# A change to a kernel

A Trainium2 kernel in raw Bass. Each change is traced through the code before it is run; then its result is given, and at the end why.

## The inputs

From the reference program:

~~~python
D_MODEL = 1024
BATCH = 1
SEQ = 256
DEPTH = 2
GRID_W = 64
CTX_LEN = 256
HEAD_DIM = 64
MIX_WIDTH = D_MODEL
N_MIX_HEADS = MIX_WIDTH // HEAD_DIM
N_DIR = 2
RET_HEADS = N_MIX_HEADS // 4
RET_WIDTH = RET_HEADS * HEAD_DIM
RET_CHUNK = 128
GDN_HEADS = N_MIX_HEADS // 4
GDN_WIDTH = GDN_HEADS * HEAD_DIM
GDN_CHUNK = 64
GDN_CONV = 5
SWA_HEADS = N_MIX_HEADS - RET_HEADS - GDN_HEADS
SWA_KV_HEADS = SWA_HEADS // 4
SWA_GROUP = SWA_HEADS // SWA_KV_HEADS
SWA_WIDTH = SWA_HEADS * HEAD_DIM
SWA_KV_WIDTH = SWA_KV_HEADS * HEAD_DIM
WINDOW = 128
ATTN_BLOCK = 128
ROPE_BASE = 10000.0
RET_COLS = 4 * RET_WIDTH
GDN_COLS = 4 * GDN_WIDTH + 2 * N_DIR * GDN_HEADS
SWA_COLS = SWA_WIDTH + 2 * SWA_KV_WIDTH
IN_COLS = RET_COLS + GDN_COLS + SWA_COLS
DENSE_FF = 2816
N_EXPERTS = 8
TOP_K = 2
EXPERT_FF = 3584
MOE_BLOCK = 128
N_DENSE_LAYERS = (DEPTH + 1) // 2
N_MOE_LAYERS = DEPTH // 2
EPS = 1e-6
kernel_name = 'hybrid_retention_deltanet_swa_moe_dit'
~~~

The reference program's inputs, by name, type and shape:

~~~text
x: float32 [1, 256, 1024]
c: float32 [1, 1024]
ctx: float32 [1, 256, 1024]
c_ctx: float32 [1024]
ada_w: float32 [2, 1024, 6144]
ada_b: float32 [2, 6144]
norm1_g: float32 [2, 1024]
w_in: float32 [2, 1024, 2832]
ret_decay: float32 [2, 2, 4]
ret_gn_g: float32 [2, 256]
gdn_conv_w: float32 [2, 5, 768]
gdn_a_log: float32 [2, 2, 4]
gdn_dt_bias: float32 [2, 2, 4]
gdn_norm_g: float32 [2, 64]
swa_sink: float32 [2, 8]
w_out: float32 [2, 1024, 1024]
norm2_g: float32 [2, 1024]
ffn_w1: float32 [1, 1024, 2816]
ffn_w3: float32 [1, 1024, 2816]
ffn_w2: float32 [1, 2816, 1024]
router_w: float32 [1, 1024, 8]
moe_w1: float32 [1, 8, 1024, 3584]
moe_w3: float32 [1, 8, 1024, 3584]
moe_w2: float32 [1, 8, 3584, 1024]
final_g: float32 [1024]
~~~

## The kernel

This version passes the check below. Parts that the changes do not touch are left out, as marked.

~~~python
from contextlib import ExitStack
import numpy as np
import concourse.bass as bass
from concourse import mybir
F32 = mybir.dt.float32
I32 = mybir.dt.int32
ALU = mybir.AluOpType
ACT = mybir.ActivationFunctionType
AX_X = mybir.AxisListType.X
P = 128
D = 1024
DT = D // P
# ... lines 13 to 27 left out
SPILL = 5
# ... lines 29 to 119 left out
    def mark(self, name, key, n=1):
        self.count[name] = self.count.get(name, 0) + n
        assert (name, key) not in self.at, (name, key)
        self.at[name, key] = self.count[name]
        return self.sem(name), n
    def when(self, name, key):
        if self.known is None:
            return self.sem(name), 1
        return self.sem(name), self.known.at[name, key]
# ... lines 129 to 133 left out
def build(nc, A, out, ctab, known):
    ctx = ExitStack()
    with ctx:
        L = Ledger(nc, ctx, known)
        mark, when = L.mark, L.when
        def sb(name, n, dt=F32):
            return ctx.enter_context(nc.sbuf_tensor(name, [P, n], dt))
# ... lines 141 to 157 left out
        psum = [ctx.enter_context(nc.psum_tensor(f"bank{i}", [P, 512], F32)) for i in range(8)]
# ... lines 159 to 249 left out
        def squares(n):
            if n == 3:
                return work[:, 2 * D:2 * D + DT * TOK].rearrange("p (k n) -> p k n", k=DT)
# ... lines 253 to 309 left out
        osb = work[:, 0:2048]
# ... lines 311 to 328 left out
        spare = table[:, CONST["diff"][0]:CONST["diff"][0] + 2 * D]
        side = (work[:, 0:2 * D], spare)
# ... lines 331 to 338 left out
        def rows_bank(u, q):
            return psum[6 + q if type(u) is int and u == 0 else q]
# ... lines 341 to 343 left out
        def sml(n):
            sm_at[0] += n
            return small[:, sm_at[0] - n:sm_at[0]]
        ab = sml(64)
        spz, spe, spl = sml(32), sml(32), sml(32)
        gl = sml(32)
        beta = sml(32)
        gex = sml(128)
        gcs = sml(32)
        kdf = sml(32)
        bgf = sml(32)
        sdec_at = sm_at[0]
        sdec = sml(32)
        ssq = sml(32)
        mx, nmx, rsm, es, den = (sml(UNITS) for _ in range(5))
        lgt, lsum, l256, ln1, ealog = sml(8), sml(4), sml(8), sml(4), sml(8)
        sink8 = sml(8)
        root, rstd = sml(TT), sml(TT)
        hroot = sml(16).rearrange("p (t i q) -> p t i q", t=TT, i=2)
        assert sm_at[0] <= 616, sm_at
        router = sb("router", 64)[:, :].rearrange("p (k e) -> p k e", k=DT)
        rt = small[:, 0:352]
        rt_at = [0]
        def rts(n):
            rt_at[0] += n
            return rt[:, rt_at[0] - n:rt_at[0]]
        lgts = rts(16).rearrange("p (t e) -> p t e", t=2)
        sel = rts(16).rearrange("p (t e) -> p t e", t=2)
        wexp = rts(16).rearrange("p (t e) -> p t e", t=2)
        less, cmp1, cmp2 = (rts(64).rearrange("p (e f) -> p e f", e=8) for _ in range(3))
        rank, over, nm1, wsum, place, intf = rts(8), rts(8), rts(2), rts(2), rts(24), rts(EXPERTS + SPILL)
        nm4, over2, at2, n_spill, n_spill2 = rts(SPILL), rts(8), rts(8), rts(1), rts(1)
# ... lines 376 to 381 stand in the diff
        gate_rows = table[:, same_at + 512:same_at + 768]
        assert centre_at + 512 <= CONST["eye"][0] and same_at + 768 <= CONST["tri"][0]
        assert GROUPS[PLAN[LAST][0]] == 1 and len(PLAN[LAST][1]) == 1 and GROUPS[PLAN[ROWS_AT][0]] == 1 and len(PLAN[ROWS_AT][1]) == 1
        def x_rows(t, q):
            return xT[:, 2 * (2 * t + q):2 * (2 * t + q) + 2, CTX:TOK]
        power = rt[:, 0:4].rearrange("p (t q) -> p t q", t=2)
        final_root, final_rstd = rt[:, 4:6], rt[:, 6:8]
        states = tmpB[:, 0:256].rearrange("p (d i n) -> p d i n", d=2, i=2)
        decayed = tmpB[:, 256:512].rearrange("p (d i n) -> p d i n", d=2, i=2)
        vnew = tmpA[:, 0:256]
        BOTH = [(t, d) for t in range(TT) for d in range(2)]
        def step_decay(n):
            at = [2 * (4 * d + t) * 2 + 2 * c for d, (t, c) in enumerate(steps(d)[n] for d in range(2))]
            apart = at[1] - at[0]
            x = small[:, sdec_at + at[0]:sdec_at + at[0] + 2 * apart].rearrange("p (d x) -> p d x", d=2)
            return x[:, :, 0:2].unsqueeze(3).broadcast_to([P, 2, 2, HD])
        VEC = [vecT[:, l * P:(l + 1) * P] for l in range(2)]
        modv = [m[:, :].rearrange("p (m v) -> p m v", v=2) for m in mods]
        condv = cond[:, :].rearrange("p (k n) -> p k n", k=DT)
        loads = []
        where = {}
        def load(key, s, pieces):
            loads.append((key, s, pieces))
            where[key] = s
        def wtile(ap, c0, n):
            return ap[:, c0:c0 + n].rearrange("(k p) n -> p k n", p=P)
        def kslot(s, n=512):
            return slot(s)[:, 0:DT * n].rearrange("p (k n) -> p k n", k=DT)
        def first_ada(s):
            return slot(s).rearrange("p (k n) -> p k n", k=4)
        def load_ada(l, n, s):
            load(("ada", l, n), s, [(kslot(s), wtile(A["ada_w"][l], n * 512, 512))])
# ... lines 414 to 454 left out
        (moe_sel_ready, moe_gathered, moe_rows_ready, moe_spread, moe_spread_ready, moe_silu_ready,
         moe_hid_ready, moe_hidT_ready, moe_y_ready, moe_scattered, moe_added, ints_ready,
         out_stored, moe_picks, last_rows_made, last_rows_kept, row_tiles_done) = [
             ctx.enter_context(nc.semaphore(n)) for n in (
# ... lines 459 to 462 left out
        x_scattered = [ctx.enter_context(nc.semaphore(f"x_scattered{t}")) for t in range(2)]
# ... lines 464 to 550 left out
        def up_bank(u, kind, g):
            return psum[1 if groups(u) == 1 and kind == "w3" else g]
# ... lines 553 to 563 left out
        def open_bank(pe, key, b):
# ... lines 565 to 569 left out
            return psum[b]
# ... lines 571 to 579 left out
        def bank(key):
            return psum[L.noted("bank", key, 0)]
# ... lines 582 to 596 left out
            def step(ins):
                n[0] += 1
                ins.then_inc(sem, 1)
            def settle():
                eng.wait_ge(sem, n[0])
            return step, settle
        @block.sync
        def _(sp):
            for t in range(TT):
                src = A["ctx"] if t < 2 else A["x"]
                sp.dma_start(xin[:, t * D:(t + 1) * D], src[0, (t % 2) * P:(t % 2 + 1) * P, :])\
                    .then_inc(*mark("x_in", t, 16))
            held = {}
            for key, s, pieces in loads:
                if key == ("sq", 0):
                    sp.dma_start(table[:, NEARLY:NCONST], ctab[:, NEARLY:NCONST])\
                        .then_inc(*mark("table_in", "all", 16))
                if s in held:
                    sp.wait_ge(*when(*L.noted("released", held[s], ("bank_full0", "-"))))
                if key in SUMS_LEAVE:
                    sp.wait_ge(*when(*L.noted("released", SUMS_LEAVE[key], ("bank_full0", "-"))))
                if key in AFTER_PHASE:
                    sp.wait_ge(phase_done, 4 * AFTER_PHASE[key])
                for i, (dst, src) in enumerate(pieces):
                    sp.dma_start(dst, src).then_inc(
# ... lines 622 to 624 left out
            def expert(u, e):
# ... lines 626 to 631 left out
                for n, (kind, c, b) in order:
                    dst = memory(u, n)
                    if first_item and before_load(u, n) == 0:
                        if n == UNREAD[0]:
                            sp.wait_ge(*full(("u", 1, 3)))
                        elif n == BESIDE[0]:
                            for d in range(2):
                                sp.wait_ge(*when("kd", (1, d, steps(d)[6][0])))
                        elif n == 0:
                            for d in range(2):
                                sp.wait_ge(*full(("go", 1, d, steps(d)[7][0])))
                        s = fixed_place[n][1] % RING // SLOT
                        if n not in BESIDE and s in held:
                            sp.wait_ge(*when(*L.noted("released", held[s], ("bank_full0", "-"))))
                    else:
                        sp.wait_ge(moe_used, before_load(u, n))
                    if kind == "w2":
                        dst = dst.rearrange("p (q n) -> p q n", q=2)
                        row = FIRST_COL[c] + 2 * P * b
                        src = w2[bass.ds(e, 1), row:row + 2 * P, :].rearrange("o (p q) n -> p (o q) n", q=2)
                    else:
                        we = w1e if kind == "w1" else w3e
                        src = we[:, b, FIRST_COL[c]:FIRST_COL[c] + 4 * STRIP[c]]
                    sp.dma_start(dst, src).then_inc(piece_sem(u, n), 16)
            for s in range(2, NSLOT):
                held.pop(s, None)
            UNREAD = (2, 3, 7, 12)
            BESIDE = tuple(n for n in range(len(stream(PLAN[0][1]))) if fixed_place[n][0] is not None and before_load(0, n) == 0)
            assert sorted(2 * SLOT + base for base in (0, 8192, GDIR, GDIR + 8192)) == \
                sorted(fixed_place[n][1] % RING for n in UNREAD)
            for u in range(STATIC):
                if u == 1:
                    sp.wait_ge(ints_ready, 1)
                i = column(u)
                expert(u, sp.value_load(ints[0:1, i:i + 1], min_val=0, max_val=EXPERTS - 1) if i else 0)
            n_over = sp.value_load(ints[0:1, 0:1], min_val=0, max_val=SPILL)
            with sp.Fori(0, SPILL) as o:
                with sp.If(o < n_over):
                    e = sp.value_load(ints[0:1, bass.ds(o + EXPERTS, 1)], min_val=0, max_val=EXPERTS - 1)
                    sp.wait_ge(moe_used, pieces_before(o + STATIC))
                    expert(o + STATIC, e)
            for t in range(2):
                for q in range(2):
                    sp.wait_ge(*when("out_row", (t, q)))
                    at = t * D + q * 512
                    sp.dma_start(out[0, t * P:(t + 1) * P, q * 512:(q + 1) * 512], osb[:, at:at + 512]).then_inc(out_stored, 16)
            sp.wait_ge(out_stored, 64)
        @block.tensor
        def _(pe):
            rot = [0]
            ada_bank = [None]
            def product(key, banks=range(8)):
                banks = [b for b in banks if b != ada_bank[0]]
                rot[0] += 1
                return open_bank(pe, key, banks[rot[0] % len(banks)])
            def mm(o, w, x, start=True, stop=True):
                return nc.tensor.matmul(o, w, x, start=start, stop=stop)
            def turn(o, x, n=P):
                return nc.tensor.transpose(o, x, ident[0:n, 0:n])
            def keep_busy(n, banks=range(8)):
                banks = [b for b in banks if b != ada_bank[0]]
                b = banks[(rot[0] + 1) % len(banks)]
                if uses[b]:
                    pe.wait_ge(L.sem(f"bank_read{b}"), uses[b])
                for _ in range(n):
                    mm(psum[b][:, 0:256], ident, table[:, 0:256])
            def turn_vectors(l):
                pe.wait_ge(*when(f"vec_in{l}", l))
                o = product(("vec", l))
                turn(o[:, 0:NVEC], vrows[0:NVEC, l * P:(l + 1) * P], NVEC).then_inc(*filled(("vec", l)))
            ada_at = [0]
            def ada_first():
                i = ada_at[0]
                m, half, j = i // 4, i // 2 % 2, 2 * (i // 4) + i % 2
                key, piece = ("ada", 0, 0), ("ada_first", m, half)
                if i == 0:
                    open_bank(pe, key, 5)
                if i % 2 == 0:
                    pe.wait_ge(*weights(piece))
                for c in range(4):
                    ins = mm(psum[5][32 * c:32 * c + 32, :], condv[:, 4 * half + c, 6 - 2 * j:38 - 2 * j],
# ... lines 713 to 719 left out
            def ada(count):
                for _ in range(count):
# ... lines 722 to 733 left out
                    for c in range(4):
                        k = 4 * half + c
                        ins = mm(psum[5][32 * c:32 * c + 32, :], condv[:, k, 6 - 2 * j:38 - 2 * j],
# ... lines 737 to 768 left out
            def norm(n, lo=0):
# ... lines 770 to 779 left out
                pe.wait_ge(*when("inverse_root", n))
# ... lines 781 to 795 left out
            def late_half():
# ... lines 797 to 803 left out
                o, w = psum[L.at["bank", key]], kslot(where[source])
# ... lines 805 to 895 left out
            def window(l):
# ... lines 897 to 918 left out
                def values(j):
# ... lines 920 to 923 left out
                    o = psum[L.at["bank", key]]
# ... lines 925 to 935 left out
                for j in range(len(pairs) + LAG + 1):
                    if l and j == 0:
                        keep_busy(5, banks)
                    if j < len(pairs):
                        scores(j)
                    if l and j == 0:
                        keep_busy(3, banks)
# ... lines 943 to 948 left out
                    if l == 0 and j == LAG:
                        keep_busy(6, banks)
# ... lines 951 to 954 left out
                    if len(pairs) <= j < len(pairs) + (2 if l else 3):
                        if j == len(pairs) + 1 - l:
                            keep_busy(4 if l else 2, range(6))
# ... lines 958 to 960 left out
                    if j == len(pairs):
                        gate_sums(l)
                        if l:
                            keep_busy(3, banks)
# ... lines 965 to 989 left out
            def retention(l):
# ... lines 991 to 1024 left out
                if l == 0:
                    keep_busy(4, range(6))
                    ada(2)
                head_scale("r", l, osq2, range(6))
            def head_scale(which, l, squared, banks):
                tiles = range(needed(l) // P, TT)
                if l or which == "g":
                    keep_busy(2, banks)
# ... lines 1033 to 1041 left out
                if l:
                    keep_busy(1, banks)
                pe.wait_ge(*when("head_inverse", (which, l)))
                for i in range(2):
                    o = product((which + "scale", l, i), banks)
# ... lines 1047 to 1050 left out
                    ins.then_inc(*filled((which + "scale", l, i)))
                if which == "g" and l == 0:
                    out_project_early(1)
            def delta_prepare(l):
# ... lines 1055 to 1068 left out
                for t in range(TT):
                    key = ("qkt", l, t)
                    if l == 0 and t == 0:
                        keep_busy(3, unread)
# ... lines 1073 to 1093 left out
            def out_channel_part(c, ks):
                w = kslot(where["wo", 1, c // 4])
                for k in ks:
                    ins = mm(psum[L.at["bank", ("woe", 1, c)]][:, early_columns(c)], w[:, k, (c % 4) * P:(c % 4 + 1) * P],
# ... lines 1098 to 1113 left out
            def delta(l):
# ... lines 1115 to 1133 left out
                if l:
                    keep_busy(2, R6)
# ... lines 1136 to 1227 left out
                keep_busy(2, R6)
# ... lines 1229 to 1256 left out
                for n in range(8):
# ... lines 1258 to 1276 left out
                    for d, (t, c) in enumerate(at_step):
# ... lines 1278 to 1283 left out
                        for i in range(2):
                            at = i * P + c * CHUNK
                            for p in range(2):
                                hp = slice(p * HD, p * HD + HD)
                                ins = mm(psum[6 + d][hp, at:at + CHUNK], states[hp, d, i, :],
# ... lines 1289 to 1308 left out
                    for i in range(2):
                        for d, (t, c) in enumerate(at_step):
# ... lines 1311 to 1314 left out
                            for p in range(2):
                                h = 2 * i + p
                                ins = mm(psum[6 + d][p * HD:p * HD + HD, at:at + CHUNK],
# ... lines 1318 to 1336 left out
            def out_project(l, lo):
                for i in range(2):
                    pe.wait_ge(*when("mixed", (l, i)))
                for n in range(2):
                    pe.wait_ge(*weights(("wo", l, n)))
                    for c in range(4):
                        m = 4 * n + c
                        if l == 0 and m < EARLY:
                            for k in (2, 3):
                                ins = mm(psum[L.at["bank", ("wo", 0, m)]][:, :], kslot(where["wo", 0, 0])[:, k, m * P:(m + 1) * P], oT[:, k, :], False, k == 3)
# ... lines 1347 to 1396 left out
            def project_by_half():
                pe.wait_ge(*weights(("gqk", 1)))
                w = [kslot(where[name, 1]) for name in ("gqk", "gvz")]
                def channel(c, cols, ks=range(DT)):
                    o = psum[L.at["bank", ("gc", 1, c)]]
# ... lines 1402 to 1415 left out
                spread_root(("rstd", 2), when("inverse_root", 2), (2, 3))
# ... lines 1417 to 1427 left out
            def ffn():
                for half, (f0, f1) in enumerate(FF_PARTS):
                    for f in range(f0, f1, 2):
                        pe.wait_ge(*weights(("up", f)))
                        (a11, a12), (a21, a22) = blocks(f)
                        for w in range(2):
# ... lines 1434 to 1439 left out
                            if u == (0, 0):
# ... lines 1441 to 1445 left out
                                spread_root(("rstd", 1), when("inverse_root", 1), (2, 3))
# ... lines 1447 to 1474 left out
                    for p in range(DT // 2):
# ... lines 1476 to 1482 left out
                        def down(name, a, x, ks=range(n)):
# ... lines 1484 to 1486 left out
                            o = psum[L.at["bank", key]]
# ... lines 1488 to 1524 left out
            for k in range(DT):
                o = product(("x", k))
                for t in range(TT):
                    ins = turn(o[:, t * P:(t + 1) * P], xin[:, t * D + k * P:t * D + (k + 1) * P])
# ... lines 1529 to 1534 left out
            keep_busy(2)
            ada(2)
            keep_busy(1, range(6))
            ada_turn(0, 0)
            keep_busy(4)
# ... lines 1540 to 1549 left out
                delta_prepare(l)
                if l == 0:
                    ada(1)
                phase_enter(2 * l + 1)
                if l == 0:
                    ada_turn(1, 0)
                delta(l)
                delta_finish(l)
                if l == 0:
                    ada_turn(1, 2)
                    assert ada_at[0] == 48
                phase_leave(("gscale", l, 1))
                if l == 0:
                    phase_enter(2)
                ada_bank[0] = None
                out_project(l, needed(l))
                if l == 0:
                    ffn()
            for q in range(2):
                for t in range(2):
                    key = ("row", t, q)
                    o = product(key)
                    for j in range(4):
                        ins = turn(o[:, j * P:(j + 1) * P], xT[:, 4 * q + j, CTX + t * P:CTX + (t + 1) * P])
                    ins.then_inc(*filled(key))
                if q == 0:
                    keep_busy(1)
            pe.wait_ge(*when("router", "chosen"))
            o = product("places")
            mm(o[:, 0:8], const("before"), sel[:, 0, :])
            mm(o[:, 8:16], const("ones"), sel[:, 0, :], True, False)
            mm(o[:, 8:16], const("before"), sel[:, 1, :], False, True).then_inc(*filled("places"))
# ... lines 1582 to 1588 stand in the diff
                for q in range(2):
                    pe.wait_ge(*drained(("row", t, q)))
            def gather(u):
                n = GROUP * groups(u)
                for q in range(2):
                    for j in range(4):
                        for t in range(2):
                            ins = mm(rows_bank(u, q)[:, j * P:j * P + n],
                                     token_row(t, 4 * q + j)[:, 0],
                                     pick[:, t * P:t * P + n], t == 0, t == 1)
                    ins.then_inc(moe_gathered, 1)
            def scatter(u):
                pe.wait_ge(moe_y_ready, u + 1)
                pe.wait_ge(moe_spread_ready, u + 1)
                G = groups(u)
                for g in range(G):
                    for half in range(2):
                        for j in range(4):
                            rows_of = slice(GROUP * j, GROUP * j + GROUP)
                            ins = mm(psum[4 + j][:, half * 256:(half + 1) * 256],
                                     yrow[rows_of, g * 256 + half * P:g * 256 + (half + 1) * P],
                                     spread[rows_of, g * 256:(g + 1) * 256], g == 0 and half == 0, g == G - 1 and half == 1)
                ins.then_inc(moe_scattered, 1)
            def gain_and_gate():
                for q in range(2):
                    for j in range(4):
                        k = 4 * q + j
                        ins = mm(psum[2 + q][:, j * P:(j + 1) * P], VEC[1][:, V_FIN + k:V_FIN + k + 1].to_broadcast([P, P]), ident,
                                 j == 0, j == 3)
                    ins.then_inc(last_rows_made, 1)
                for k in range(DT):
                    j, at = k // 2, k % 2 * P
                    ins = mm(psum[5][GROUP * j:GROUP * (j + 1), at:at + P], modv[1][:, 40 + k, 0:1].to_broadcast([P, GROUP]), ident,
                             k % 2 == 0, k % 2 == 1)
                ins.then_inc(last_rows_made, 1)
            def turn_x():
                for (t, q), b in OUT_BANK.items():
                    if b == 0:
                        pe.wait_ge(moe_hid_ready, multiplied_before(LAST) + 1)
                    for j in range(4):
                        mm(psum[b][:, j * P:(j + 1) * P], xT[:, 4 * q + j, CTX + t * P:CTX + (t + 1) * P], ident, j == 0, False)
            def scatter_rows(u):
# ... lines 1631 to 1637 left out
                if again:
                    for (t, q), b in OUT_BANK.items():
                        mm(psum[b][:, :].rearrange("p (a b) -> p a b", a=2), ident, x_rows(t, q), True, False)
                for g in range(G):
                    for turn_of in range(2):
                        if g or turn_of:
                            pe.wait_ge(row_tiles_done, rounds_before(u) + 4 * (2 * g + turn_of))
                        for (t, q), b in OUT_BANK.items():
# ... lines 1646 to 1648 left out
                            mm(psum[b][:, j % 2 * 256:(j % 2 + 1) * 256],
                               spread[rows_of, g * 256 + t * P:g * 256 + (t + 1) * P],
                               yrow[rows_of, g * 256:(g + 1) * 256], False, last)                                .then_inc(x_scattered[t] if last else row_tiles_done, 1)
            def item(u, deferred):
# ... lines 1653 to 1685 left out
                def down(i, between={}):
                    c = cs[i]
                    last = down_pieces(c) - 1
                    for b in range(last + 1):
# ... lines 1690 to 1693 left out
                        for q, g in by_group if b == 0 else sorted(by_group):
                            if (b, q) == (0, 0):
                                pe.wait_ge(moe_hidT_ready, done0 + (i * G + g + 1))
                            for s in range(4):
                                ins = mm(psum[6 + g // 2][GROUP * s:GROUP * (s + 1), g % 2 * 256:(g % 2 + 1) * 256],
# ... lines 1699 to 1703 left out
                        if is_static(u) and u == LAST and last - 4 <= b < last:
                            for _ in range(3 if b < last - 1 else 2):
                                mm(psum[1][:, 0:256], ident, table[:, 0:256])
                def turn_spread():
# ... lines 1708 to 1710 left out
                    for x in range(2 * G):
                        g, t = divmod(x, 2)
                        ins = turn(psum[4 + x // 4][:, x % 4 * P:(x % 4 + 1) * P],
# ... lines 1714 to 1746 left out
            n_over = pe.value_load(ints[0:1, 0:1], min_val=0, max_val=SPILL)
            with pe.Fori(0, SPILL) as o:
                with pe.If(o < n_over):
# ... lines 1750 to 1755 left out
        def _(act):
            step, settle = stepper(act, "act_step")
            def fn(o, i, f, **kw):
                return nc.scalar.activation(o, i, f, **kw)
# ... lines 1760 to 1780 left out
            for k in range(1, DT, 2):
                act.wait_ge(*full(("x", k)))
                fn(xT[:, k, :], bank(("x", k))[:, :], ACT.Copy).then_inc(*read(("x", k)))
# ... lines 1784 to 1797 left out
            def ada_rows(l, g):
# ... lines 1799 to 1801 left out
                fn(arow[:, :], bank(("ada", l, g))[:, :], ACT.Copy).then_inc(*read(("ada", l, g)))
            def norm(n, lo=0):
# ... lines 1804 to 1813 left out
                fn(root[:, lo // P:TT], bank(("ss", n))[:, lo // P:TT], ACT.Sqrt, bias=eps, scale=1.0 / D)\
# ... lines 1815 to 1821 left out
                if n == 0:
                    for k in range(DT):
                        act.wait_ge(*when("normed", (n, k)))
                        fn(hT[:, k, 0:CTX], hT[:, k, 0:CTX], ACT.Identity, bias=mod[:, k, 1:2],
                           scale=mod[:, DT + k, 1:2]).then_inc(*mark("mod_ctx", (n, k)))
                    return
                for k in range(DT):
                    act.wait_ge(*when("normed", (n, k)))
                    if lo == 0:
                        step(fn(hT[:, k, 0:CTX], hT[:, k, 0:CTX], ACT.Identity,
                                bias=mod[:, k, 1:2], scale=mod[:, DT + k, 1:2]))
                    fn(hT[:, k, CTX:TOK], hT[:, k, CTX:TOK], ACT.Identity, bias=mod[:, k, 0:1],
                       scale=mod[:, DT + k, 0:1]).then_inc(*mark("mod", (n, k)))
            def norm_by_half():
# ... lines 1836 to 1843 left out
                def modulate(k, cols, s, name, at):
                    fn(hT[:, k, cols], hT[:, k, cols], ACT.Identity, bias=mod[:, k, s:s + 1],
                       scale=mod[:, DT + k, s:s + 1]).then_inc(*mark(name, at))
# ... lines 1847 to 1852 left out
                fn(root[:, 0:2], bank(("ss_ctx", 1))[:, 0:2], ACT.Sqrt, bias=eps, scale=1.0 / D).then_inc(*read(("ss_ctx", 1)))
# ... lines 1854 to 1863 left out
                fn(first[0], bank(key)[:, 0:CTX], ACT.Copy).then_inc(*read(key))
                key = ("ss", 1)
                act.wait_ge(*full(key))
                fn(root[:, 2:4], bank(key)[:, 2:4], ACT.Sqrt, bias=eps, scale=1.0 / D).then_inc(*read(key))
# ... lines 1868 to 1872 left out
                fn(first[1], bank(key)[:, 0:CTX], ACT.Copy).then_inc(*read(key))
            def norm_after_ffn():
# ... lines 1875 to 1880 left out
                def modulate(k, cols, s, ready, name):
                    act.wait_ge(*ready)
                    fn(hT[:, k, cols], hT[:, k, cols], ACT.Identity, bias=mod[:, k, s:s + 1],
                       scale=mod[:, DT + k, s:s + 1]).then_inc(*mark(name, (2, k)))
# ... lines 1885 to 1888 left out
                fn(root[:, 0:2], bank(key)[:, 0:2], ACT.Sqrt, bias=eps, scale=1.0 / D).then_inc(*read(key))
# ... lines 1890 to 1896 left out
                fn(root[:, 2:4], bank(key)[:, 2:4], ACT.Sqrt, bias=eps, scale=1.0 / D).then_inc(*read(key))
                for k in range(DT):
                    modulate(k, lat_cols, 0, when("normed", (2, k)), "mod")
            def first_products(lo, hi):
                for i in range(lo, hi):
# ... lines 1902 to 1906 left out
                    fn(in_first[i % 2], bank(key)[:, 0:CTX], ACT.Copy).then_inc(*read(key))
            def project(l):
# ... lines 1909 to 1911 left out
                for c in range(6 if l else 0):
# ... lines 1913 to 1915 left out
                    fn(cin[:, c, s0:2, 2:258], bank(key)[:, s0 * CTX:TOK].rearrange("p (s n) -> p s n", n=CTX),
                       ACT.Copy).then_inc(*read(key))
# ... lines 1918 to 1936 left out
                step(fn(spe, spe, ACT.Exp, scale=-1.0))
                for d in range(2):
                    step(fn(beta[:, 16 * d:16 * d + 16].rearrange("p (t h) -> p t h", t=TT),
                            ab.rearrange("p (t c) -> p t c", t=TT)[:, :, 8 + 4 * d:12 + 4 * d], ACT.Exp, scale=-1.0))
# ... lines 1941 to 1943 left out
            def decays(l, h):
# ... lines 1945 to 1947 left out
                step(fn(m[:, 0:512], const("diff"), ACT.Exp, scale=lgt[:, h:h + 1], bias=l256[:, h:h + 1]))
                fn(growth(h), const("diff"), ACT.Exp, scale=ln1[:, h:h + 1], bias=l256[:, 4 + h:5 + h])\
                    .then_inc(*mark("decays_exp", (l, h)))
            def window(l):
                pairs = window_pairs(l)
                def turned(j):
                    nk = CTX if pairs[j][1] < 2 else TOK
                    for p in range(2):
                        key = ("pt", l, j, p)
                        act.wait_ge(*full(key))
                        fn(pT(j, p)[:, 0:nk], bank(key)[:, 0:nk], ACT.Copy).then_inc(*read(key))
                def out_tile(m):
# ... lines 1960 to 1963 left out
                    if l:
                        fn(oT[:, 3 + m:5 + m, CTX:TOK], bank(key)[:, :].rearrange("p (c n) -> p c n", c=2), ACT.Copy)\
                            .then_inc(*read(key))
                    else:
                        fn(oT[:, 4 + m, :], bank(key)[:, :], ACT.Copy).then_inc(*read(key))
                for j in range(len(pairs) + LAG + 2):
# ... lines 1970 to 1974 left out
                    if j < len(pairs):
# ... lines 1976 to 1978 left out
                        for p in range(2):
# ... lines 1980 to 1983 left out
                            fn(prob(i, nk), bank(("sc", l, j, p))[:, 0:nk], ACT.Exp, scale=SCALE, bias=nmx[:, one_col],
# ... lines 1985 to 1998 left out
            def retention(l):
# ... lines 2000 to 2008 left out
                for i in range(2):
                    key = ("ro", l, i)
                    act.wait_ge(*full(key))
                    fn(oraw2[i][:, lo:TOK], bank(key)[:, lo:TOK], ACT.Copy).then_inc(*read(key))
# ... lines 2013 to 2025 left out
            def delta_prepare(l):
                for t in range(TT):
# ... lines 2028 to 2032 left out
                    fn(tok[:, t, 0:512], bank(key)[:, :], ACT.Copy).then_inc(*read(key))
                act.wait_ge(*when("squares_summed", (l, 3)))
                fn(ssq, ssq, ACT.Sqrt, bias=eps).then_inc(*mark("qk_square", (l, "root")))
                for t in range(TT):
                    key = ("qkt", l, t)
                    act.wait_ge(*full(key))
                    fn(qkT[:, :, t * P:(t + 1) * P], bank(key)[:, :].rearrange("p (c n) -> p c n", c=4), ACT.Copy)\
                        .then_inc(*read(key))
            def delta(l):
                def copy_out(key, dst, n=512):
                    act.wait_ge(*full(key))
                    fn(dst, bank(key)[:, 0:n], ACT.Copy).then_inc(*read(key))
                for t, d in BOTH:
                    key = ("kq", l, d, t)
                    act.wait_ge(*full(key))
                    fn(gKQ(d, t), bank(key)[:, :].rearrange("p (x n) -> p x n", x=2), ACT.Copy).then_inc(*read(key))
# ... lines 2049 to 2052 left out
                def right_sides(t, d):
                    for h in range(4):
                        at, hs = 16 * d + 4 * t + h, slice(h * HD, h * HD + HD)
                        step(fn(grp(gRW[d], t, 256)[:, hs], tok[:, t, 256 + h * HD:256 + h * HD + HD], ACT.Copy,
                                scale=bgf[:, at:at + 1]))
                        ins = fn(grp(gRU[d], t, 256)[:, hs], tok[:, t, 512 + h * HD:512 + h * HD + HD], ACT.Copy,
                                 scale=beta[:, at:at + 1])
# ... lines 2060 to 2065 left out
                for p in range(2):
# ... lines 2067 to 2069 left out
                    fn(gCrossed(p), bank(key)[:, :].rearrange("p (t x) -> p t x", t=2), ACT.Copy).then_inc(*read(key))
                def first_sums(half, p):
# ... lines 2072 to 2074 left out
                    fn(gS(half, p), bank(key)[:, :], ACT.Copy).then_inc(*read(key))
# ... lines 2076 to 2099 left out
            def ffn():
                for half, (f0, f1) in enumerate(FF_PARTS):
                    for f in range(f0, f1, 2):
                        for w in range(2):
                            u = (f, w)
                            if f:
                                act.wait_ge(*full(("h1", u)))
                                act.wait_ge(*drained(("h2", (f - 2, w)) if f > f0 else ("y6", (0, 2 + w))))
                                fn(first[w], bank(("h1", u))[:, 0:CTX], ACT.Copy).then_inc(*read(("h1", u)))
# ... lines 2109 to 2113 left out
                    for p in range(DT // 2):
                        key = ("y1", (half, p))
                        if (half, p) != (1, DT // 2 - 1):
                            act.wait_ge(*full(key))
                            act.wait_ge(*drained(("y6", (half, p - 2)) if p >= 2 else ("h6", (f1 - 2, p))))
                            fn(first[p % 2], bank(key)[:, 0:CTX], ACT.Copy).then_inc(*read(key))
# ... lines 2120 to 2123 left out
            def phase_leave():
                step(fn(one[:, 0:1], eps, ACT.Copy))
# ... lines 2126 to 2154 left out
            act.wait_ge(*when("inverse_root", 3))
            for q in range(2):
                for t in range(2):
                    key = ("row", t, q)
                    act.wait_ge(*full(key))
                    fn(token_row(t, 4 * q, 4), bank(key)[:, :].rearrange("p (k n) -> p k n", k=4), ACT.Copy, scale=rstd[:, 2 + t:3 + t])\
# ... lines 2161 to 2166 left out
            fn(one[:, 0:1], eps, ACT.Copy).then_inc(*mark("route_exp", 0))
            def rows_out(u):
                n = GROUP * groups(u)
                for q in range(2):
                    act.wait_ge(moe_gathered, rows_taken(u) * 2 + (q + 1))
                    for j in range(4):
                        k = 4 * q + j
                        ins = fn(item_rows(u)[:, k, 0:n], rows_bank(u, q)[:, j * P:j * P + n], ACT.Identity,
                                 bias=modv[1][:, 24 + k, 0:1], scale=modv[1][:, 32 + k, 0:1])
                    ins.then_inc(moe_rows_ready, 1)
            def item(u):
                G, cs, done0 = groups(u), chunks_of(u), multiplied_before(u)
                def silu(i):
                    n = STRIP[cs[i]]
                    if i or not (type(u) is int and u == 0):
                        act.wait_ge(moe_hidT_ready, done0 + i * G)
                    for g in range(G):
                        wait_up(act, u, "w1", i, g)
                        fn(hid[:, g * STRIP[0]:g * STRIP[0] + n], up_bank(u, "w1", g)[:, 0:n], ACT.Silu).then_inc(moe_silu_ready, 1)
                def spread_out():
                    act.wait_ge(moe_spread, u + 1)
                    for at in range(0, G * 256, 512):
                        to = min(G * 256, at + 512)
                        ins = fn(spread[:, at:to], psum[4 + at // 512][:, 0:to - at], ACT.Copy)
                    ins.then_inc(moe_spread_ready, 1)
                for i in range(len(cs)):
                    silu(i)
                spread_out()
                if type(u) is int and u == ROWS_AT:
                    for i, (to, bank_of, n) in enumerate(((gain_rows[0], 2, 512), (gain_rows[1], 3, 512), (gate_rows, 5, 256))):
                        act.wait_ge(last_rows_made, i + 1)
                        fn(to, psum[bank_of][:, 0:n], ACT.Copy).then_inc(last_rows_kept, 1)
                if is_static(u) and u + 1 in OWN:
                    rows_out(u + 1)
            rows_out(0)
            for u in range(STATIC):
                item(u)
            act.wait_ge(ints_ready, 1)
            n_over = act.value_load(ints[0:1, 0:1], min_val=0, max_val=SPILL)
            with act.Fori(0, SPILL) as o:
                with act.If(o < n_over):
                    rows_out(o + STATIC)
                    item(o + STATIC)
            preload_sqrt()
# ... lines 2211 to 2216 stand in the diff
                act.wait_ge(*when("mean_square", t))
                fn(final_root[:, t:t + 1], final_root[:, t:t + 1], ACT.Sqrt, bias=eps, scale=1.0 / D)\
                    .then_inc(*mark("final_root", t))
            square_row(0, 0)
            square_row(0, 1)
            square_row(1, 0)
# ... lines 2223 to 2228 stand in the diff
            step, settle = stepper(dve, "dve_step")
            def halves(lo):
                return ([(slice(0, CTX), 1)] if lo == 0 else []) + [(slice(CTX, TOK), 0)]
            v.memset(cond[:, :], 0.0).then_inc(*mark("cond_zero", 0))
            def vectors(l):
                dve.wait_ge(*full(("vec", l)))
                v.tensor_copy(VEC[l][:, 0:NVEC], bank(("vec", l))[:, 0:NVEC]).then_inc(*read(("vec", l)))
            for k in range(0, DT, 2):
                dve.wait_ge(*full(("x", k)))
                v.tensor_copy(xT[:, k, :], bank(("x", k))[:, :]).then_inc(*read(("x", k)))
            vectors(0)
            def ada(l, g):
                key = ("adaT", l, g)
                dve.wait_ge(*full(key))
                dve.wait_ge(*drained(("vec", l)))
                ms = slice(16 * g, 16 * g + 16)
                v.tensor_tensor(modv[l][:, ms, :].rearrange("p (j c) v -> p j c v", j=4),
                                bank(key)[:, 0:32].rearrange("p (c j v) -> p j c v", c=4, j=4),
                                VEC[l][:, ms].rearrange("p (j c) -> p j c", j=4).unsqueeze(3)
                                .broadcast_to([P, 4, 4, 2]), ALU.add).then_inc(*read(key))
                dve.wait_ge(*drained(key))
                if g != 1:
                    w = g // 2
                    m = modv[l][:, 24 * w + 8:24 * w + 16, :]
                    gain = VEC[l][:, V_N2 if w else V_N1:][:, 0:8].unsqueeze(2).broadcast_to([P, 8, 2])
                    v.scalar_tensor_tensor(out=m, in0=m, scalar=1.0, in1=gain, op0=ALU.add, op1=ALU.mult)\
                        .then_inc(*mark("scales", (l, w)))
            def add_squares(n, k, lo=0):
                dve.wait_ge(*when("square", (n, k)))
                if k > 1:
                    dve.wait_ge(*when("squares_added", (n, k - 1)))
                a = squares(n)[:, 0, lo:TOK]
# ... lines 2261 to 2274 left out
            def norm(n, lo=0):
# ... lines 2276 to 2280 left out
                v.reciprocal(rstd[:, lo // P:TT], root[:, lo // P:TT]).then_inc(*mark("inverse_root", n))
# ... lines 2282 to 2392 left out
            def project(l):
# ... lines 2394 to 2438 left out
                step(v.reciprocal(beta, beta))
# ... lines 2440 to 2461 left out
            def window(l):
# ... lines 2463 to 2487 left out
                def normalize(j):
# ... lines 2489 to 2492 left out
                    v.reciprocal(den[:, cols], den[:, cols]).then_inc(*mark("divisor", (l, j)))
# ... lines 2494 to 2561 left out
            def head_inverse(which, l, base, name):
# ... lines 2563 to 2565 left out
                v.reciprocal(hroot[:, t0:TT], hroot[:, t0:TT]).then_inc(*mark("head_inverse", (which, l)))
                for i in range(2):
                    if which == "r":
                        dve.wait_ge(*drained(("rmean", l, i)))
                    key = (which + "scale", l, i)
# ... lines 2571 to 2573 left out
                for i in range(2):
                    dve.wait_ge(*when(name, (l, i)))
                    dve.sem_inc(*read((which + "scale", l, i)))
            def delta_prepare(l):
# ... lines 2578 to 2586 left out
                step(v.reciprocal(ssq, ssq))
# ... lines 2588 to 2753 left out
            def norm_by_half():
# ... lines 2755 to 2768 left out
                v.reciprocal(rstd[:, 0:2], root[:, 0:2]).then_inc(*mark("root_ctx", 1))
# ... lines 2770 to 2782 left out
                v.reciprocal(rstd[:, 2:4], root[:, 2:4]).then_inc(*mark("inverse_root", 1))
# ... lines 2784 to 2932 left out
            def norm_after_ffn():
# ... lines 2934 to 2941 left out
                v.reciprocal(rstd[:, 0:2], root[:, 0:2]).then_inc(*mark("root_ctx", 2))
# ... lines 2943 to 2956 left out
                v.reciprocal(rstd[:, 2:4], root[:, 2:4]).then_inc(*mark("inverse_root", 2))
# ... lines 2958 to 3026 left out
            v.reciprocal(rstd[:, 2:TT], root[:, 2:TT]).then_inc(*mark("inverse_root", 3))
            dve.wait_ge(*full("logits"))
            dve.wait_ge(*drained("bias"))
            dve.wait_ge(*when("inverse_root", 3))
# ... lines 3031 to 3107 left out
            step(v.reciprocal(wsum, wsum))
# ... lines 3109 to 3174 left out
            def add_rows(u):
# ... lines 3176 to 3178 left out
                for k in range(DT):
                    ins = v.scalar_tensor_tensor(out=xT[:, k, CTX:TOK], in0=psum[4 + k // 2][:, k % 2 * LAT:(k % 2 + 1) * LAT],
# ... lines 3181 to 3184 left out
            def item(u, deferred):
# ... lines 3186 to 3206 left out
                    add_rows(u - 1)
                if len(cs) == 1:
                    next_picks()
                multiply(0)
                if len(cs) == 2:
                    next_picks()
                for i in range(1, len(cs)):
                    multiply(i)
                if not is_static(u) or u == LAST:
                    return
                dve.wait_ge(moe_used, pieces_before(u) + len(stream(cs)))
                for at in range(0, G * 256, 512):
                    to = min(G * 256, at + 512)
                    ins = v.tensor_copy(yrow[:, at:to], psum[6 + at // 512][:, 0:to - at])
                ins.then_inc(moe_y_ready, 1)
            for u in range(STATIC):
                item(u, u > 0)
            def gated_rows(overs):
                dve.wait_ge(moe_used, overs * NPIECE + FIXED)
                v.tensor_tensor(yrow[:, 0:256], psum[6][:, 0:256], gate_rows, ALU.mult).then_inc(moe_y_ready, 1)
                v.tensor_tensor(yrow[:, 256:512], psum[6][:, 256:512], gate_rows, ALU.mult)
                v.tensor_tensor(yrow[:, 512:1024].rearrange("p (g n) -> p g n", g=2), psum[7][:, :].rearrange("p (g n) -> p g n", g=2),
                                gate_rows.unsqueeze(1).broadcast_to([P, 2, 256]), ALU.mult).then_inc(moe_y_ready, 1)
            n_over = dve.value_load(ints[0:1, 0:1], min_val=0, max_val=SPILL)
            dve.wait_ge(last_rows_kept, 3)
            with dve.Fori(0, SPILL) as o:
                with dve.If(o < n_over):
                    gated_rows(o)
                    for t in range(2):
                        dve.wait_ge(x_scattered[t], o * 2 + 2)
                    for (t, q), b in OUT_BANK.items():
                        ins = v.tensor_copy(x_rows(t, q), psum[b][:, :].rearrange("p (a b) -> p a b", a=2))
# ... lines 3239 to 3257 stand in the diff
            step, settle = stepper(pool, "pool_step")
            def conv(l):
                pool.wait_ge(*(when("down_done", (1, DT // 2 - 1)) if l else full(("ss", 0))))
                if l:
                    step(g.memset(cin[:, 0:2, 0, :], 0.0))
                    settle()
                step(g.memset(cin[:, :, :, 0:2], 0.0))
                g.memset(cin[:, :, :, 258:260], 0.0).then_inc(*mark("pads", l))
                pool.wait_ge(*drained(("vec", l)))
                pool.wait_ge(*when("pads", l))
                for c in range(5 if l else 6):
                    if l:
                        pool.wait_ge(*drained(("gc", l, c)))
                    else:
                        pair_done(pool, c // 2)
                    for k in range(5):
                        w = VEC[l][:, V_CONV + 6 * k + c:V_CONV + 6 * k + c + 1]
                        x = cin[:, c, :, k:k + 256]
                        tap = taps[:, (k % 2) * 512:(k % 2) * 512 + 512].rearrange("p (s n) -> p s n", s=2)
                        if k == 0:
                            step(g.tensor_scalar(acc[:, c], x, w, None, ALU.mult))
                            continue
                        step(g.tensor_scalar(tap, x, w, None, ALU.mult))
                        settle()
                        ins = g.tensor_tensor(acc[:, c], acc[:, c], tap, ALU.add)
                        if k < 4:
                            step(ins)
                    ins.then_inc(*mark("conv", (l, c)))
            def window(l):
                for j, (m, t) in enumerate(window_pairs(l)):
                    pool.wait_ge(*when("divisor", (l, j)))
                    for p in range(2):
# ... lines 3290 to 3352 left out
def kernel(**inputs):
# ... lines 3354 to 3360 left out
    for _ in range(2):
# ... lines 3362 to 3365 left out
        out = nc.dram_tensor("out_0_dram", (1, LAT, D), _mybir.dt.float32, kind="ExternalOutput").ap()
# ... lines 3367 to 3369 left out
~~~

## The check

Each version is built for the chip and then run in the instruction-level simulator with its race detector on. The run must end, and the outputs must be finite and agree with the reference within bounds. A version can fail by a data race, a semaphore race, a deadlock, NaN or inf, wrong values, a read of memory that it has not written, or a refusal by the build. The simulator fills memory that was never written with NaN and refuses most reads of bytes that still belong to an earlier tile.

## Change 1, to the kernel above

~~~diff
--- before.py
+++ after.py
@@ -376,6 +376,8 @@
         itemf = small[:, 352:352 + 6 * (ITEMS + 1)]
         items = itemf.rearrange("p (i u) -> p i u", i=6)
         poolone = sb("poolone", 1)
+        def out_part(t, q):
+            return osb[:, t * D + q * 512:t * D + (q + 1) * 512]
         OUT_BANK = {(0, 0): 2, (0, 1): 3, (1, 0): 5, (1, 1): 0}
         same_at, centre_at = CONST["same"][0], CONST["centre"][0]
         gain_rows = (table[:, same_at:same_at + 512], table[:, centre_at:centre_at + 512])
@@ -1582,7 +1584,7 @@
             o = product("counts")
             mm(o[:, 0:8], const("ones"), sel[:, 0, :], True, False)
             mm(o[:, 0:8], const("ones"), sel[:, 1, :], False, True).then_inc(*filled("counts"))
-            keep_busy(3)
+            keep_busy(1)
             for b in range(8):
                 pe.wait_ge(L.sem(f"bank_read{b}"), uses[b])
             for t in range(2):
@@ -2211,6 +2213,8 @@
             def square_row(t, q):
                 if q == 0:
                     act.wait_ge(x_scattered[t], n_over * 2 + 2)
+                else:
+                    act.wait_ge(*when("gained", (t, q)))
                 fn(gates[:, (2 * t + q) * 512:(2 * t + q + 1) * 512], psum[OUT_BANK[t, q]][:, :], ACT.Square,
                    accum_out=power[:, t, q:q + 1]).then_inc(*mark("power", (t, q)))
             def root_row(t):
@@ -2223,6 +2227,9 @@
             root_row(0)
             square_row(1, 1)
             root_row(1)
+            act.wait_ge(*when("final_inverse", 1))
+            act.wait_ge(*when("gained", (1, 1)))
+            fn(out_part(1, 1), out_part(1, 1), ACT.Copy, scale=final_rstd[:, 1:2]).then_inc(*mark("out_row", (1, 1)))
         @block.vector
         def _(dve):
             v = nc.vector
@@ -3239,19 +3246,36 @@
                     ins.then_inc(moe_added, 1)
                     item(o + STATIC, False)
             gated_rows(n_over)
-            for t in range(2):
+            def gained(t, q):
+                if q:
+                    dve.wait_ge(x_scattered[t], n_over * 2 + 2)
+                else:
+                    dve.wait_ge(*when("power", (t, q)))
+                v.tensor_tensor(out_part(t, q), psum[OUT_BANK[t, q]][:, :], gain_rows[q], ALU.mult).then_inc(*mark("gained", (t, q)))
+            def mean_square(t):
                 for q in range(2):
                     dve.wait_ge(*when("power", (t, q)))
                 v.tensor_tensor(final_root[:, t:t + 1], power[:, t, 0:1], power[:, t, 1:2], ALU.add)\
                     .then_inc(*mark("mean_square", t))
-            for t in range(2):
+            def inverse_root(t):
                 dve.wait_ge(*when("final_root", t))
-                step(v.reciprocal(final_rstd[:, t:t + 1], final_root[:, t:t + 1]))
-                settle()
-                for q in range(2):
-                    v.scalar_tensor_tensor(out=osb[:, t * D + q * 512:t * D + (q + 1) * 512], in0=psum[OUT_BANK[t, q]][:, :],
-                                           scalar=final_rstd[:, t:t + 1], in1=gain_rows[q],
-                                           op0=ALU.mult, op1=ALU.mult).then_inc(*mark("out_row", (t, q)))
+                v.reciprocal(final_rstd[:, t:t + 1], final_root[:, t:t + 1]).then_inc(*mark("final_inverse", t))
+            def out_row(t, q):
+                dve.wait_ge(*when("final_inverse", t))
+                dve.wait_ge(*when("gained", (t, q)))
+                v.tensor_scalar(out_part(t, q), out_part(t, q), final_rstd[:, t:t + 1], None, ALU.mult)\
+                    .then_inc(*mark("out_row", (t, q)))
+            gained(0, 1)
+            gained(0, 0)
+            gained(1, 1)
+            mean_square(0)
+            gained(1, 0)
+            inverse_root(0)
+            out_row(0, 0)
+            mean_square(1)
+            out_row(0, 1)
+            inverse_root(1)
+            out_row(1, 0)
         @block.gpsimd
         def _(pool):
             g = nc.gpsimd
~~~

### Trace

1. The hunks, in order.
 - Hunk 1 adds `out_part(t, q)`, the 512-column view of `osb` at `t * D + q * 512`. `osb` is `work[:, 0:2048]`.
 - Hunk 2 (TensorE) changes `keep_busy(3)` to `keep_busy(1)` before the `bank_read` waits.
 - Hunk 3 (ScalarE) makes `square_row(t, 1)` wait on a new name, `gained`. The banks come from `OUT_BANK`: 2, 3, 5, 0.
 - Hunk 4 (ScalarE) adds waits on `final_inverse` 1 and `gained` (1, 1), then an in-place scaled Copy on `out_part(1, 1)`, marked `out_row` (1, 1).
 - Hunk 5 (VectorE) splits the fused output operation into `gained` and `out_row`, and puts `mean_square` and the reciprocal (`inverse_root`) into functions of their own. VectorE marks `out_row` only for (0,0), (0,1) and (1,0).

2. `keep_busy`. It issues n matmuls into `banks[(rot[0] + 1) % len(banks)]` and does not change `rot`. With n = 1 the bank and the wait are the same and two matmuls fewer run. No increment hangs on them. This closes on the body of `keep_busy`.

3. Can the tail deadlock? The ScalarE order is sq(0,0), sq(0,1), sq(1,0), root 0, sq(1,1), root 1, Copy. The VectorE order is g(0,1), g(0,0), g(1,1), mean 0, g(1,0), inv 0, out(0,0), mean 1, out(0,1), inv 1, out(1,0).
 - First trips: sq(0,0) and g(0,1) need only `x_scattered[0]`. g(0,0) needs power (0,0). sq(0,1) needs g(0,1).
 - Middle trips: g(1,1) and sq(1,0) need `x_scattered[1]`. Mean 0 needs power (0,0) and (0,1). Root 0 needs mean 0. g(1,0) needs power (1,0), issued before root 0. Inv 0 needs root 0.
 - Last trips: sq(1,1) needs g(1,1). Mean 1 needs power (1,1). Root 1 needs mean 1, inv 1 needs root 1, and the Copy needs inv 1.
 No cycle exists.

4. Do two engines meet in a PSUM bank? The Trainium skill's PSUM page says that any two engines on one bank and quadrant collide, two reads included.
 - Bank 2: sq(0,0), then g(0,0) behind power (0,0).
 - Bank 3: g(0,1), then sq(0,1) behind `gained`.
 - Bank 5: sq(1,0), then g(1,0) behind power (1,0).
 - Bank 0: g(1,1), then sq(1,1) behind `gained`.
 TensorE is ordered by `x_scattered[t]`. Each round adds 2 per t, one for each q, so `n_over * 2 + 2` means both banks of t after the last round. While g(0,1) reads bank 3, TensorE may still write banks 5 and 0, which are different banks. The pairs are disjoint.

5. Are operands written before they are read?
 - `gain_rows` is covered by `dve.wait_ge(last_rows_kept, 3)`.
 - The in-place VectorE rows wait for both `final_inverse` and `gained`, so the same-engine read-after-write has a semaphore.
 - `mean_square` waits for `power`, and the reciprocal waits for `final_root`.
 - The ScalarE Copy reads `final_rstd[:, 1:2]` and `out_part(1, 1)` behind both of its waits.
 A VectorE `tensor_tensor` with one PSUM input and one SBUF input is within the PSUM rule. A [P, 1] scale is an operand form that ACTIVATE takes. All closed.

6. Are earlier writes to `osb` safe? `gained` now writes `work[:, 0:2048]` before the squares end. The definition of `gates` and the last users of `side` are in left-out lines, so overlap cannot be settled and the verdict does not use it.

7. Values of the names. `mark` does `self.count[name] = self.count.get(name, 0) + n` and stores that count for the key. `when` returns `self.known.at[name, key]`, and the semaphore is `self.sem(name)`, one per name. The stored value is therefore the rank in build order, and it equals the runtime value only if increments land in that order.
 - `gained` is marked by VectorE alone, in its issue order: (0,1)=1, (0,0)=2, (1,1)=3, (1,0)=4. That is consistent.
 - `final_inverse` is VectorE alone: 0 is 1 and 1 is 2. Also consistent.
 - `mean_square` is VectorE alone, while `power` and `final_root` are ScalarE alone. These hold too.

8. `out_row`. Before the change VectorE made all four marks. Now `mark("out_row", (1, 1))` stands in the ScalarE block and the other three in the VectorE block. Do the ranks still name unique increments? The ScalarE block is written first, so taken in textual order the ranks are (1,1)=1, (0,0)=2, (0,1)=3, (1,0)=4. The sync queue then waits in its loop order for 2, 3, 4, 1.
 At run time out(0,0) brings 1 and out(0,1) brings 2. inv 1 follows out(0,1) on the strict FIFO VectorE queue, and only then can the Copy start.
 The remaining two are out(1,0) on VectorE and the Copy on ScalarE. Both depend on `final_inverse` 1. Neither waits for the other.

9. Does anything order the third and fourth increments? out(1,0) waits for `final_inverse` 1 and `gained` (1,0). The Copy waits for `final_inverse` 1 and `gained` (1,1). No line joins them. The value 3 can come from VectorE or from ScalarE, and `sp.wait_ge(*when("out_row", (0, 1)))`, which is ≥ 3, can be met by either.

10. Does that move wrong data? With ranks 2, 3, 4, 1, the store of (0,0) starts once out(0,0) and out(0,1) are done. The store of (0,1) starts once those and one more are done. The stores of (1,0) and (1,1) follow a count of 4, when everything is done. The bytes are therefore right in this order, and the numbers would agree with the reference.
 If VectorE's block were built first, the ranks would be 1, 2, 3, 4. Then the wait ≥ 3 for (1,0) could be met by the ScalarE Copy while out(1,0) still writes. In either order the value 3 belongs to no single increment.

11. Correction to step 10's comfort: right bytes do not clear the version. The check also fails a wait that different increments can meet. The wait for 3 is exactly that, and it is on the path of every run. `x_scattered` and `row_tiles_done` differ, since only TensorE increments them. The new sharing is of two compute engines on one counted name with no ordering edge.

12. Weighing. Order, banks and operands of the new tail close by steps 3 to 5. The one fault found is certain in structure: `out_row` receives its last two increments from unordered engines while the sync queue waits for an intermediate value. With the textual ranks no data race follows, so the semaphore race should be what is reported. The `gates` and `work` overlap stays unseen and ranks below it. The forecast is a semaphore race on `out_row`. What remains for a pass is that the detector tolerates the ambiguous third increment.

Verdict before the run: it fails with a semaphore race (chance of passing: 10 in 100).

### Result

The version failed with a semaphore race.

~~~text
SemaphoreRace: SP (I-2098) waits for semaphore $161 out_row >= 3, which can be met by Activation (I-16780) (incremented it to 3) and also by DVE (I-20675) (incremented it to 4): on hardware the wait may pass after either.
~~~

## Trying a fix

Steps 8 and 9 found this: SP's `out_row` >= 3 is met by Activation I-16780, the Copy, or in the other order by DVE I-20675, `out_row(1, 0)`, here shown reaching 4. One repair is to count the two engines apart; `final_root` is already ScalarE's alone.

~~~diff
--- before.py
+++ after.py
@@ -675,5 +675,5 @@
             for t in range(2):
                 for q in range(2):
-                    sp.wait_ge(*when("out_row", (t, q)))
+                    sp.wait_ge(*when("final_root" if (t, q) == (1, 1) else "out_row", (t, q)))
                     at = t * D + q * 512
                     sp.dma_start(out[0, t * P:(t + 1) * P, q * 512:(q + 1) * 512], osb[:, at:at + 512]).then_inc(out_stored, 16)
@@ -2230,5 +2230,5 @@
             act.wait_ge(*when("final_inverse", 1))
             act.wait_ge(*when("gained", (1, 1)))
-            fn(out_part(1, 1), out_part(1, 1), ACT.Copy, scale=final_rstd[:, 1:2]).then_inc(*mark("out_row", (1, 1)))
+            fn(out_part(1, 1), out_part(1, 1), ACT.Copy, scale=final_rstd[:, 1:2]).then_inc(*mark("final_root", (1, 1)))
         @block.vector
         def _(dve):
~~~

`out_row` now counts 1, 2, 3 on VectorE alone. The Copy raises `final_root` to 3 after both roots; its wait on `final_inverse` 1 also follows VectorE's wait for `final_root` 2. SP waits for that 3 before storing (1, 1), so no store loses its guard. No semaphore is added. The remaining risk is an overlap of `osb` and `gates` in left-out lines, or another race that this report hid; a pass is likely. Chance of passing: 85 in 100.

The patched version passed the check.

The pass confirms that the check accepts `out_row` counted by VectorE alone and the Copy counted on `final_root`; it was not run on a chip. The patch cures the ambiguity and adds no order: the store of (0, 1) now waits for two rows, not for a third as well. No part of the change is given up, though `final_root` now also names an output row. The risk named for `osb` and `gates` rested on left-out lines.

## Why change 1 failed

A wait for a count is sound when each increment it does not count is ordered after the wait or after the increments it counted. `mark` and `when` assume this by numbering a name's increments in build order. Before the change all four marks of `out_row` stood on VectorE, whose queue kept them in that order.

By the code, the failing version's ranks still guarded every store, so a chip too should store the right bytes and only the check objects; it was not run on a chip. The patch removes an ambiguous count, not a wrong store.

The trace in hindsight. The forecast was right, and by the right cause. Steps 8 and 9 decided it, and step 10's account of the bytes recounts correctly. The message settles step 12's remaining doubt, whether the detector tolerates the ambiguous increment, and it fits the textual ranks: its instruction numbers rise from SP to Activation to DVE. The value 3 alone would not tell them apart, since step 10's other order also has a wait for 3. Step 6 rested on left-out lines; the patched version keeps the same `osb` writes and `gates` squares and passed the simulator, which settles the doubt there only.

To carry over. When one of several increments of a counted semaphore moves to another engine, check for every value waited on that each increment the wait does not count comes after the wait or after the increments it does count. If that does not hold, one repair is to count the moved increment on a semaphore that its new engine alone increments; the check asks for this order even where the stored bytes would come out right.
